# A change to a kernel

A Trainium2 kernel in Tile. Each change is traced through the code before it is run; then its result is given, and at the end why.

## The inputs

From the reference program:

~~~python
D_MODEL = 1024
BATCH = 1
SEQ = 256
DEPTH = 1
LRU_WIDTH = 512
LRU_BLOCKS = 8
LRU_BD = LRU_WIDTH // LRU_BLOCKS
LRU_C = 8.0
CONV_W = 4
DIFF_HEADS = 4
DIFF_HD = 64
DIFF_QBLK = 128
SWA_HEADS = 8
SWA_KV_HEADS = 2
SWA_GROUP = SWA_HEADS // SWA_KV_HEADS
SWA_HD = 64
WINDOW = 128
SWA_BLK = WINDOW
N_BRANCHES = 3
BRANCH_WIDTH = 512
REL_BUCKETS = 32
REL_MAX_DIST = 128
N_ATTN_HEADS = DIFF_HEADS + SWA_HEADS
N_EXPERTS = 32
TOP_K = 4
D_FF = 1024
SWIGLU_LIMIT = 7.0
SWIGLU_ALPHA = 1.702
MOE_BLK = 128
NORM_EPS = 1e-6
NEG_INF = -1e30
IN_SPLITS = (LRU_WIDTH, LRU_WIDTH,
             DIFF_HEADS * 2 * DIFF_HD, DIFF_HEADS * 2 * DIFF_HD, DIFF_HEADS * 2 * DIFF_HD,
             SWA_HEADS * SWA_HD, SWA_KV_HEADS * SWA_HD, SWA_KV_HEADS * SWA_HD,
             N_BRANCHES * D_MODEL)
IN_WIDTH = sum(IN_SPLITS)
MEM_LEN = 256
SSM_WIDTH = 512
SSM_GROUP = 16
SSM_GROUPS = SSM_WIDTH // SSM_GROUP
SSM_STATE = 64
DSA_HEADS = 8
DSA_HEAD_DIM = 64
IDX_HEADS = 4
IDX_DIM = 64
def setup_inputs(seed=0):
    out = dict(first_inputs(seed))
    for name, value in second_inputs(seed + 1).items():
        if name != "x":
            out[name + "_2"] = value
    return out
def setup_inputs(seed=0):
    import zlib
    import numpy as np
    out = dict(_drawn_inputs(seed))
    spreads = {}
    factors = {'norm_mix': 3.009,
     'lru_ba': 8.0,
     'lru_bx': 8.0,
     'diff_qnorm': 3.5,
     'diff_knorm': 8.0,
     'diff_subln': 3.221,
     'swa_qnorm': 6.079,
     'swa_knorm': 4.982,
     'swa_sinks': 5.72,
     'b1': 4.225,
     'b2': 5.015,
     'g_mem_2': 8.0,
     'lam_re_2': 200.0,
     'c_re_2': 175.616,
     'g_q_2': 30.292,
     'g_k_2': 28.281,
     'g_qm_2': 8.0,
     'g_km_2': 8.0,
     'b_expert_2': 34.092,
     'lam_im_2': 64.0,
     'log_dt_2': 64.0,
     'b_re_2': 64.0,
     'b_im_2': 64.0,
     'c_im_2': 64.0,
     'w_glu_2': 4.536,
     'g_ffn_2': 6.79,
     'b_group_2': 8.0}
    for name, (base, spread) in spreads.items():
        noise = np.random.default_rng([zlib.crc32(name.encode()), seed]).standard_normal(out[name].shape)
        drawn = base * np.exp(spread * noise) if base else spread * noise
        out[name] = jnp.asarray(drawn.astype(out[name].dtype))
    for name, factor in factors.items():
        out[name] = (out[name] * factor).astype(out[name].dtype)
    return out
~~~

## The kernel

This version passes the check below. Parts that the changes do not touch are left out, as marked.

~~~python
import math
from contextlib import ExitStack
import numpy as np
import concourse.bass as bass
import concourse.tile as tile
from concourse import mybir
from concourse._compat import with_exitstack
F32 = mybir.dt.float32
F32R = mybir.dt.float32r
BF = mybir.dt.bfloat16
I32 = mybir.dt.int32
AF = mybir.ActivationFunctionType
# ... lines 13 to 28 left out
GROUPS1 = [[(0, 0, 64), (1, 0, 32), (2, 0, 32)], *([(i, 0, 64), (i, 64, 32), (i + 1, 0, 32)] for i in range(3, 13, 2)),
           *([(i, 0, 64), (i + 1, 0, 32), (i + 2, 0, 32)] for i in range(13, 31, 3)), [(31, 0, 32)]]
def shape_constants():
# ... lines 32 to 51 left out
    return {k: np.asarray(v, np.float32) for k, v in parts.items()}, hot.reshape(33, 766).astype(np.float32)
# ... lines 53 to 59 left out
def lay_out(g):
    consts, hot = shape_constants()
    first = {"c": as_columns(g["c"]), "norm_mix": as_columns(g["norm_mix"]), "b_ada": as_columns(g["b_ada"]),
             **{n: v for n, v in consts.items() if n != "anti"}}
# ... lines 64 to 79 left out
    key = 31 - e + 100000 * (e == 0)
    rank, places = [None] * 32, [None] * 32
    order = {96: iter(range(1, 6)), 64: iter([0, *range(6, 12)]), 32: iter(range(12, 32))}
    for group in GROUPS1:
        for i, s0, m in group:
            places[i] = s0 + m
    for i, n in enumerate(places):
        rank[i] = next(order[n])
    route["key_row"], route["rank"], route["places"] = on_all(np.float32(key)), on_all(np.float32(rank)), on_all(np.float32(places))
    route["key_col"] = np.tile(np.float32(key).reshape(32, 1), (4, 1))
# ... lines 90 to 110 left out
def packed(g):
    packs, hot = lay_out(g)
    arrays = {n: np.concatenate(list(p.values()), 1) for n, p in packs.items()}
    spans = {}
    for n, p in packs.items():
        o = 0
        for k, v in p.items():
# ... lines 118 to 128 left out
def two_block_kernel(ctx: ExitStack, tc: tile.TileContext, A, spans, out, stop=None, dbg=None, only=None):
# ... lines 130 to 137 left out
    NRING = 2
    ring = ctx.enter_context(tc.tile_pool(name="ring", bufs=NRING))
    const = ctx.enter_context(tc.tile_pool(name="const", bufs=1))
    res = ctx.enter_context(tc.tile_pool(name="res", bufs=1))
    dram = ctx.enter_context(tc.tile_pool(name="dram", bufs=1, space=DRAM))
    rings = [[ring, NRING, 0, "ring"]]
    def chunk(parts):
        i = next((i for i, r in enumerate(rings) if r[2] < r[1]), None)
        if i is None:
            for r in rings:
                r[2] = 0
            i = 0
        rings[i][2] += 1
        w = rings[i][0].tile([128, 4096], F32, tag="w", name="w")
        for view, src in parts(w):
            nc.sync.dma_start(view, src)
        return w
    opened = {}
    def open_ring(name, n, side):
# ... lines 157 to 165 stand in the diff
    def load_cols(mat, c0, n):
        kt = mat.shape[0] // 128
        return chunk(lambda w: [(w[:, 0:kt * n].rearrange("p (k f) -> p k f", k=kt),
                                 mat[:, c0:c0 + n].rearrange("(k p) f -> p k f", p=128))])[:, 0:kt * n].rearrange("p (k f) -> p k f", k=kt)
    def column_blocks(mat, c0, n):
        w = load_cols(mat, c0, n)
        return [w[:, k, :] for k in range(w.shape[1])]
    def row_blocks(parts):
        w = chunk(lambda w: parts(w.rearrange("p (k f) -> p k f", k=4))).rearrange("p (k f) -> p k f", k=4)
        return [w[:, k, 512 * dc:512 * dc + 512] for dc in range(2) for k in range(4)]
    packs = {}
    def load_pack(pool, name, eng):
        packs[name] = pool.tile(list(A[name].shape), F32, name=name)
        eng.dma_start(packs[name], A[name])
    def C(name, k=0, n=1):
# ... lines 181 to 189 left out
    def rsqrt(pool, y, ms, scale, tag):
# ... lines 191 to 195 left out
        for _ in range(3):
# ... lines 197 to 199 left out
    def expm1_small(pool, q, s, x, tag):
        shape = list(x.shape)
# ... lines 202 to 214 left out
    def exp_small(pool, y, x, tag):
        q = pool.tile(list(x.shape), F32, tag=tag + "q", name=tag + "q")
        s = pool.tile(list(x.shape), F32, tag=tag + "s", name=tag + "s")
# ... lines 218 to 225 left out
    class Weights:
        def __init__(self, pool, depth, specs):
            self.pool, self.depth, self.ready, self.after = pool, depth, [], None
            self.blocks = self.all_blocks(specs)
        def fill(self):
            while len(self.ready) < self.depth:
                self.more((V, G)[len(self.ready) % 2])
# ... lines 233 to 235 left out
        def more(self, eng=V):
            w = next(self.blocks, None)
            if w is None:
                if self.after and len(self.after.ready) < self.after.depth:
# ... lines 240 to 243 left out
            self.ready.append((hi, lo))
        def product(self, ps, lhs, nk, done):
            hi, lo = lhs
            p = {}
            for h in range(0, nk, 4):
                for t in range(2):
                    for kk in range(4):
                        whi, wlo = self.ready[0 if t else kk]
# ... lines 252 to 257 left out
                        if t:
                            self.ready.pop(0)
# ... lines 260 to 263 left out
    class Lanes:
        def __init__(self, n):
            self.lanes, self.left = [[] for _ in range(n + 1)], {}
# ... lines 267 to 272 left out
        def step(self, lane, entry):
# ... lines 274 to 276 left out
            r = next(entry[1], self)
            if r is self:
# ... lines 279 to 282 left out
        def advance(self):
            for entry in list(self.lanes[-1]):
# ... lines 285 to 288 left out
        def until(self, *names):
            while any(self.left.get(n) for n in names):
                yield
        def run(self, main):
            for _ in main:
# ... lines 294 to 326 left out
    def mixer1(cx):
        ps = cx.enter_context(tc.tile_pool(name="psA", bufs=2, space=PSUM))
        tail = cx.enter_context(tc.tile_pool(name="tailA", bufs=1))
# ... lines 330 to 335 left out
        pa = main.enter_context(tc.tile_pool(name="pa1", bufs=1, side="right"))
# ... lines 337 to 356 left out
        with tc.tile_pool(name="t0", bufs=1, side="right") as t0:
# ... lines 358 to 396 left out
            for k in range(8):
                hk = t0.tile([128, 256], F32, tag="hk", name="hk", bufs=4)
                V.tensor_scalar(hk, xT[:, k, :], s1[:, k:k + 1], mc[:, k:k + 1], op0=OP.mult, op1=OP.add)
                act(hT[0][:, k, :], xT[:, k, :], AF.Identity, scale=s1[:, k:k + 1], bias=mc[:, k:k + 1])
# ... lines 401 to 403 left out
        pa = main.enter_context(tc.tile_pool(name="pa2", bufs=1, side="right"))
        sm = main.enter_context(tc.tile_pool(name="smA", bufs=2, side="right"))
# ... lines 406 to 452 left out
        lanes.add(2, "bias", bias_stream())
# ... lines 454 to 465 left out
        hb = pa.tile([128, 8], F32)
        def small_stream():
# ... lines 468 to 492 left out
            V.tensor_scalar(hb[:, 0:4], CW("lru_ba"), 0.5, None, op0=OP.mult)
            V.tensor_scalar(hb[:, 4:8], CW("lru_bx"), 0.5, None, op0=OP.mult)
# ... lines 495 to 511 left out
        ready = {}
# ... lines 513 to 545 left out
        def diff_stream(hp, b):
            yield from lanes.until("dq", "dk", "small")
            W = 128 * (b + 1)
            sc = [ps.tile([128, 2, 256], F32, tag="sc", name="sc") for _ in range(2)]
# ... lines 550 to 559 left out
            for m in range(2):
                for a in range(2):
                    act(s_[:, m, a, :W], s_[:, m, a, :W], AF.Exp, bias=mx[:, m, a:a + 1], accum_out=l[:, m, a:a + 1])
# ... lines 563 to 573 left out
            aT = sm.tile([128, 2, 2, 128], F32, tag="aT", name="aT", bufs=4)
            act(aT[:, :, :b + 1, :], pt[:, :, :b + 1, :], AF.Copy)
            yield 2
            po = ps.tile([128, 2, 128], F32, tag="o", name="po")
            for a in range(2):
                for kt in range(b + 1):
                    PE.matmul(po[:, a, :], aT[:, a, kt, :], dv[:, kt, 128 * (2 * hp + a):128 * (2 * hp + a) + 128],
                              start=(kt == 0), stop=(kt == b))
            on = sm.tile([128, 256], F32, tag="on", name="on")
# ... lines 583 to 589 left out
        def swa_stream(gp, b):
            yield from lanes.until("sq", "skv")
            W = 128 * (b + 1)
            sc = [ps.tile([128, 2, 256], F32, tag="sc", name="sc") for _ in range(2)]
# ... lines 594 to 610 left out
            for kv in range(2):
                for a in range(2):
                    act(s_[:, kv, a, :W], s_[:, kv, a, :W], AF.Exp, bias=mx[:, kv, a:a + 1], accum_out=l[:, kv, a:a + 1])
# ... lines 614 to 621 left out
            for a in range(2):
# ... lines 623 to 626 left out
                aT = sm.tile([128, 2, 2, 128], F32, tag="aT", name="aT", bufs=4)
                act(aT[:, :, :b + 1, :], pt[:, :, :b + 1, :], AF.Copy)
                aTs.append(aT)
# ... lines 630 to 638 left out
        def lru_stream():
# ... lines 640 to 650 left out
            for i in range(4):
# ... lines 652 to 654 left out
                act(ta[:, i, :], p[:, 0, :], AF.Tanh, scale=0.5, bias=hb[:, i:i + 1])
                act(ti[:, i, :], p[:, 1, :], AF.Tanh, scale=0.5, bias=hb[:, 4 + i:5 + i])
                act(ta[:, i, :], ta[:, i, :], AF.Tanh, scale=sp[:, i:i + 1], bias=sp[:, i:i + 1])
# ... lines 658 to 687 left out
        def main1():
            first = True
            for what, *at in PLAN1:
                if what == "gate":
                    yield from gate(*at)
                elif what == "up":
                    n, = at
                    yield from lanes.until(("lru", "diff", "swa")[n])
                    if n == 0:
                        pair("lru", 0)
                        for t in range(2):
                            split(*(x[:, :, 128 * t:128 * t + 128] for x in o["lru"]), ti[:, :, 128 * t:128 * t + 128])
                        yield from lanes.until("ada")
                        V.tensor_tensor(mc[:, 24:48], mc[:, 24:48], CW("b_ada")[:, 24:48], OP.add)
                        main.close()
# ... lines 703 to 708 stand in the diff
                            if n == 0 and dc and not i:
                                turn_merged(range(2))
                            yield
                    first = False
                else:
                    name, = at
                    yield from W.product(pj, hT, 8, lambda t, p: on_tm(name, t, p))
                    if name == "dv":
                        for hp in range(2):
                            lanes.add(hp, "diff", *(diff_stream(hp, b) for b in (1, 0)))
                    elif name == "skv":
                        for gp in range(2):
                            lanes.add(gp, "swa", *(swa_stream(gp, b) for b in (1, 0)))
                    elif name == "gr":
                        lanes.add(2, "lru", lru_stream())
# ... lines 724 to 730 left out
        for dc in range(2):
            def done(t, p):
# ... lines 733 to 735 left out
                E1["r"].piece(t, dc)
            for i, _ in enumerate(W.product(pj, hT, 8, done)):
                if (dc, i) == (0, 1):
                    E1["r"] = start_route1(ps)
                    b1_steps = split_b1()
                if (0, 1) <= (dc, i) <= (1, 0):
                    next(b1_steps)
                elif (dc, i) == (1, 1):
                    for _ in b1_steps:
                        pass
                    E1["r"].turn(0)
                elif (dc, i) == (1, 2):
                    E1["r"].product(0)
        if stop == "x1":
            dump(xres)
            return True
        E1["r"].turn(1)
        E1["r"].product(1)
        finish_route1(ps, E1["r"])
        if stop == "route":
# ... lines 756 to 761 stand in the diff
        m8 = pool.tile([128, 2, 8], F32, name=tag + "m8")
        rp = pool.tile([128, 2, n + 8 - ntop], F32, name=tag + "rp")
        sel = pool.tile([128, 2, n], F32, name=tag + "sel")
        V.memset(lg[:, :, n:], SENT)
        for t in range(2):
            V.max(m8[:, t, :], lg[:, t, :])
        V.memset(m8[:, :, ntop:], SENT)
        for t in range(2):
            V.match_replace(rp[:, t, :], m8[:, t, :], lg[:, t, :], GONE)
        V.tensor_scalar(sel, rp[:, :, 0:n], GONE, None, op0=OP.is_equal)
        return sel, m8
    class Route:
        def __init__(self, ps, pm, pr, w, n, gcol, grow, xT):
            self.ps, self.pm, self.pr, self.n, self.grow = ps, pm, pr, n, grow
            self.xT = xT
# ... lines 777 to 781 left out
            self.tri = pm.tile([128, 128], BF, name="tri")
            V.tensor_copy(self.tri, CW("strict"))
# ... lines 784 to 826 left out
                        for eng, sl in ((V, slice(0, 640)), (G, slice(640, 1024))):
                            eng.tensor_tensor(self.u[:, t, sl], self.u[:, t, sl], b[:, t, sl], OP.subtract)
                    yield
        def places(self, sel, tag, meanwhile):
            selb = self.selb = self.pr.tile([128, 2, 32], BF, name=tag + "selb")
            V.tensor_copy(selb, sel)
            p = self.ps.tile([128, 2, 32], F32, tag="tp", name=tag + "pp")
            PE.matmul(p[:, 0, :], self.tri, selb[:, 0, :], start=True, stop=True)
            PE.matmul(p[:, 1, :], self.tri, selb[:, 1, :], start=True, stop=False)
            PE.matmul(p[:, 1, :], self.one, selb[:, 0, :], start=False, stop=True)
            pn = self.ps.tile([128, 32], F32, tag="tp", name=tag + "pn")
            for t in range(2):
                PE.matmul(pn, self.one, selb[:, t, :], start=(t == 0), stop=(t == 1))
            next(meanwhile)
            pos = self.pm.tile([128, 2, 32], F32, name=tag + "pos")
# ... lines 842 to 848 stand in the diff
        start, end = (pm.tile([128, 32], F32, name=n) for n in ("start", "end"))
        n = pm.tile([1, 1], I32, name="n_over")
        for t in range(2):
            V.tensor_tensor(over[:, t, :], pos[:, t, :], cap, OP.subtract)
        V.tensor_tensor(start, cntb, cap, OP.subtract)
        V.tensor_scalar(start, start, 0.0, 1.0 / 32, op0=OP.max, op1=OP.mult)
        V.tensor_scalar(start, start, 0.5 - 1.0 / 64, None, op0=OP.add)
        V.tensor_scalar(start, start, RMAGIC, None, op0=OP.add)
        V.tensor_scalar(start, start, RMAGIC, None, op0=OP.subtract)
        V.tensor_tensor_scan(end, ones.to_broadcast([128, 32]), start, 0.0, op0=OP.mult, op1=OP.add)
# ... lines 859 to 865 stand in the diff
        acc = [[pso.tile([128, 512], F32, name=f"acc{j}{t}") for t in range(2)] for j in range(2)]
        iota = CW("iota256")
        def bank(tag):
            return psm.tile([128, 512], F32, tag=tag, name="p" + tag, bufs=t_bufs if tag == "t" else 1)
        def hot(oh, col, s0, m):
            for t in range(2):
                V.tensor_scalar(oh[:, t, :], iota[:, s0:s0 + m], col[:, t, :], None, op0=OP.is_equal)
            return oh
        def oh_tile(m, x):
            return mt.tile([128, 2, 64], BF, tag="oh" + x, name="oh")[:, :, 0:m]
        def xg_tile(m, x, bufs):
            return mt.tile([128, 512], F32, tag="xg" + x, name="xg", bufs=bufs)[:, 0:8 * m].rearrange("p (k m) -> p k m", k=8)
        def glu_tile(m, x):
            return mt.tile([128, w2_rows // 2], F32, tag="glu" + x, name="glu" + x)[:, 0:w2_rows * m // 128]
        def gather(oh, xg, m, tag):
            pg = bank(tag)[:, 0:8 * m].rearrange("p (k m) -> p k m", k=8)
            for k in range(8):
                for i in range(3):
                    for t in range(2):
                        PE.matmul(pg[:, k, :], block(hb[i][:, t, :], k), oh[:, t, :],
                                  start=(i == 0 and t == 0), stop=(i == 2 and t == 1))
            act(xg, pg, AF.Copy)
# ... lines 888 to 892 left out
        def turn(g, m, x, tag):
            nf = w2_rows * m // 128 // 128
# ... lines 895 to 897 left out
            aT = mt.tile([128, w2_rows // 256, 128], F32, tag="aT" + x, name="aT")
            h = max(nf // 2, 1)
            act(aT[:, 0:h], pt[:, 0:128 * h].rearrange("p (c n) -> p c n", n=128), AF.Copy)
            if nf > h:
                V.tensor_copy(aT[:, h:nf], pt[:, 128 * h:128 * nf].rearrange("p (c n) -> p c n", n=128))
            return aT
        def down(py, aT, w2, q, m):
            n2, dw = w2_rows // 128, 8 * m
            nf = n2 * m // 128
            for f in range(4 * q, 4 * q + 4):
                j, c = divmod(f, nf)
                for d in range(128 // m):
                    PE.matmul(py[m * d:m * d + m, 0:dw], aT[:, c, m * j:m * j + m], w2[:, f % 4, dw * d:dw * d + dw],
                              start=(f == 0), stop=(f == n2 - 1))
        def collect(ys, p0, py, m):
            dw = 8 * m
            for d in range(128 // m):
                o_, i_ = ys[p0:p0 + m, dw * d:dw * d + dw], py[m * d:m * d + m, 0:dw]
# ... lines 916 to 919 left out
        def combine(wT, ys, m, last=False):
            for t in range(2):
                for j in range(2):
                    PE.matmul(acc[j][t], wT[0:m, t, :], ys[0:m, 512 * j:512 * j + 512], start=False, stop=last)
        def overflow():
            over, start, end, n, ids = items
            at, col, wcol = (mt.tile(s, F32, name="ov" + x) for x, s in (("at", [128, 1]), ("col", [128, 2, 1]), ("wcol", [128, 2, 1])))
            row, tmp = (mt.tile([128, 32], F32, name="ov" + x) for x in ("row", "tmp"))
            one_e, base = (mt.tile([128, 1], F32, name="ov" + x) for x in ("e", "base"))
            e_int = mt.tile([1, 1], I32, name="ovint")
            woh = mt.tile([128, 2, 32], F32, name="ovwoh")
            wT = mt.tile([32, 2, 128], F32, name="ovwT")
            ys = mt.tile([128, 1024], F32, tag="xy", name="ovys")
            V.memset(at, 0.0)
            count = nc.values_load(n, engines=ALL, min_val=0, max_val=64, skip_runtime_bounds_check_because="1024 places fill at most 64 items")
            def picked(dst, src):
                V.tensor_tensor(tmp, src, row, OP.mult)
                V.tensor_reduce(dst, tmp, AX.X, OP.add)
            with tc.For_i(0, count, 1):
                V.tensor_scalar(row, start, at, None, op0=OP.is_le)
                V.tensor_scalar(tmp, end, at, None, op0=OP.is_gt)
                V.tensor_tensor(row, row, tmp, OP.mult)
                picked(one_e, ids)
                V.tensor_copy(e_int, one_e[0:1, :])
                picked(base, start)
                V.tensor_tensor(base, base, at, OP.subtract)
                for t in range(2):
                    picked(col[:, t, :], over[:, t, :])
                    picked(wcol[:, t, :], wt[:, t, :])
# ... lines 949 to 971 stand in the diff
            for i, s0, m in group:
                segs[i].append((gi, p0, s0, m))
                p0 += m
        m0 = segs[0][0][3]
        xg = xg_tile(m0, "", 2)
        gather(hot(oh_tile(m0, ""), (pos if pos0 is None else pos0)[:, :, 0:1], 0, m0), xg, m0, "u")
        for t in range(2):
            for j in range(2):
                PE.matmul(acc[j][t], tri[:, 0:1].to_broadcast([128, 128]), hb[0][:, 0, 0:512], start=True, stop=False)
        pend = gnow = None
# ... lines 982 to 988 stand in the diff
            ab = psm.tile(up_shape, F32, tag="ab", name="ab")
            m0 = segs[e][0][3]
            mx = segs[e][1][3] if len(segs[e]) > 1 else 0
            for gi, p0, s0, m in segs[e]:
                if gi != gnow:
                    gnow, rows_ = gi, sum(x[2] for x in groups[gi])
                    woh, wT, ys = (mt.tile(shape, F32, tag=tag, name=tag)
                                   for tag, shape in (("woh", [128, 2, 128]), ("wT", [128, 2, 128]), ("ys", [128, 1024])))
                for t in range(2):
                    V.tensor_scalar(woh[:, t, p0:p0 + m], iota[:, s0:s0 + m], pos[:, t, e:e + 1], wt[:, t, e:e + 1],
                                    op0=OP.is_equal, op1=OP.mult)
            p0, px = segs[e][0][1], segs[e][-1][1]
            g = glu_tile(m0, "")
            if mx:
                s0 = segs[e][1][2]
                ohx, xgx, gx = hot(oh_tile(mx, "x"), pos[:, :, e:e + 1], s0, mx), xg_tile(mx, "x", 1), glu_tile(mx, "x")
            if e < 31:
                mn = segs[e + 1][0][3]
                oh = hot(oh_tile(mn, ""), pos[:, :, e + 1:e + 2], 0, mn)
            for q in range(n_up):
                if q == n_up - 1 and mx:
                    up_part(abx, xgx, wc[q], q, mx)
                    bias(abx, e, mx)
                up_part(ab, xg, wc[q], q, m0)
# ... lines 1013 to 1015 left out
                if mx and q < n_up - 1:
                    up_part(abx, xgx, wc[q], q, mx)
            bias(ab, e, m0)
            if mx:
                glu(mt, abx, gx, mx)
            glu(mt, ab, g, m0)
            if e < 31:
                xg = xg_tile(mn, "", 2)
                gather(oh, xg, mn, "u")
# ... lines 1025 to 1028 left out
                weights_T(woh, wT, 128, "t")
                pend = (wT, ys, rows_)
            aT = turn(g, m0, "", "t")
            py = bank("t")
            if beside:
                beside(e)
            if mx:
                aTx = turn(gx, mx, "x", "u")
                pyx = bank("u")
            for q in range(len(w2)):
                parts = [(py, aT, w2[q], q, m0)] + ([(pyx, aTx, w2[q], q, mx)] if mx else [])
                for part in parts if q % 2 else parts[::-1]:
                    down(*part)
            if mx:
                collect(ys, px, pyx, mx)
            collect(ys, p0, py, m0)
# ... lines 1045 to 1050 stand in the diff
        combine(*pend, last=True)
        return acc, mt
    E1 = {}
    def setup_experts1():
        E1["stack"] = cx = new_stack()
        pm = cx.enter_context(tc.tile_pool(name="pm", bufs=1, side="right"))
        b1p = pm.tile([96, 2048], BF)
        b2s = pm.tile([32, 1024], F32)
        nc.sync.dma_start(b2s, A["b2"][0])
        E1["route"] = new_stack()
        pr = E1["route"].enter_context(tc.tile_pool(name="pr", bufs=1, side="right"))
        load_pack(pr, "route", nc.sync)
        xT = pr.tile([128, 8, 256], F32)
        b1f = xT[0:96].rearrange("p a b -> p (a b)")
        for i in range(3):
            nc.sync.dma_start(b1f[32 * i:32 * i + 32, :], A["b1"][0])
        E1.update(pm=pm, pr=pr, xT=xT, b1f=b1f, b1p=b1p, b2s=b2s)
    def split_b1():
        b1f, b1p = E1["b1f"], E1["b1p"]
# ... lines 1070 to 1081 left out
    def start_route1(ps):
        pm, pr = E1["pm"], E1["pr"]
# ... lines 1084 to 1086 left out
        route = Route(ps, pm, pr, w, 32, gn, grow, E1["xT"])
# ... lines 1088 to 1099 left out
    def finish_route1(ps, route):
# ... lines 1101 to 1107 left out
        parts = route.split3("hb")
        next(parts)
        sel, m8 = top_mask(pr, lg, 4, 32, "r1")
        pos, pn = route.places(sel, "s1", parts)
        key = pr.tile([128, 32], F32)
        V.scalar_tensor_tensor(key, pn, 32.0, CW("key_row"), op0=OP.mult, op1=OP.add)
# ... lines 1114 to 1121 left out
        V.tensor_scalar(perm, key[0:32, :], keyc[:, 0:1], None, op0=OP.is_gt)
# ... lines 1123 to 1139 left out
        wt1 = pm.tile([128, 2, 32], F32)
        for t in range(2):
            act(wt1[:, t, :], lg[:, t, 0:32], AF.Exp, bias=nm[:, t:t + 1])
        next(parts)
        V.tensor_tensor(wt1, wt1, sel, OP.mult)
        sw = pr.tile([128, 2], F32)
        V.tensor_reduce(sw, wt1, AX.X, OP.add)
        V.reciprocal(sw, sw)
        V.tensor_tensor(wt1, wt1, sw.unsqueeze(2).to_broadcast([128, 2, 32]), OP.mult)
        for _ in parts:
            pass
        pT = ps.tile([32, 2, 128], F32, tag="tp", name="pwt")
        for t in range(2):
            PE.transpose(pT[:, t, :], wt1[:, t, :], ident)
# ... lines 1154 to 1156 left out
        for t in range(2):
            PE.transpose(pp[:, t, :], pos[:, t, :], ident)
# ... lines 1159 to 1167 left out
        items = overflow_items(pm, cnts, pos1, CW("places"), ids, one_col)
        E1.update(pos0=pos, pos=pos1, items=items, ids=id_int, b1sel=b1sel, e_col=e_col, wt=w1t, wtT=wtT, hb=route.parts, tri=route.tri)
# ... lines 1170 to 1173 left out
    def experts1(cx):
        b1p, b2s, b1sel, hb, wt1, pos, wtT = (E1[n] for n in ("b1p", "b2s", "b1sel", "hb", "wt", "pos", "wtT"))
        xsel = E1["pm"].tile([96, 1], BF)
        cx.push(E1["stack"].pop_all())
        def loads(i):
            e = i
            if isinstance(i, int) and i:
                e = nc.values_load(E1["ids"][0:1, i:i + 1], engines=(ET.SP,), min_val=0, max_val=31, skip_runtime_bounds_check_because="an expert's number")
            for q in range(4):
                yield E1["ahead"].pop(0) if E1["ahead"] else load_w1(e, q)
            for j in range(2):
                w = chunk(lambda w: [(w.rearrange("p (k f) -> p k f", k=4),
                                      A["w2"][0][e][512 * j:512 * j + 512, :].rearrange("(k p) f -> p k f", p=128))])
                yield w.rearrange("p (k f) -> p k f", k=4)
        def up_part(ab, xg, w, q, m):
            nt, nb = 128 // m, m // 32
            for kk in range(2):
                k = 2 * q + kk
                for b in range(nb):
                    for j in range(nt):
                        c0 = 512 * (nb * j + b)
                        PE.matmul(ab[m * j:m * j + m, 512 * b:512 * b + 512], xg[:, k, :], w[:, kk, c0:c0 + 512], start=(k == 0), stop=False)
        def bias(ab, i, m):
            if isinstance(i, int):
                col = b1sel[:, i:i + 1]
            else:
                col = xsel
                V.tensor_scalar(col, E1["e_col"][0:96, :], i[0:96, :], None, op0=OP.is_equal)
            nt, nb = 128 // m, m // 32
            for b in range(nb):
                for j in range(nt):
                    c0 = 512 * (nb * j + b)
                    PE.matmul(ab[m * j:m * j + m, 512 * b:512 * b + 512], col.to_broadcast([96, m]), b1p[:, c0:c0 + 512],
                              start=False, stop=True)
        def glu(mt, ab, g, m):
            nb = m // 32
            n = 256 * nb
            v = ab[:, 0:512 * nb].rearrange("p (f two) -> p two f", two=2)
            l = mt.tile([128, 512], F32, tag="gs", name="gs")[:, 0:n]
# ... lines 1213 to 1217 left out
        def add_b2(acc):
            for t in range(2):
                for j in range(2):
                    PE.matmul(acc[j][t], wtT[:, t, :], b2s[:, 512 * j:512 * j + 512], start=False, stop=False)
        prep = []
        def between(e, bank, acc, mt):
            if e == 16:
                add_b2(acc)
            if e == 16:
                close_ring("ring2b")
                prep.append(prepare2(bank))
                prep.append(next(prep[0]))
            if e == 29:
                gate_rows(bank, mt)
            some(e)
        def gate_rows(bank, mt):
            E1["gf"] = gf = mt.tile([128, 1024], F32, tag="xy", name="gf")
            for j in range(2):
                p = bank("u")
                for k in range(4):
                    PE.matmul(p[:, 128 * k:128 * k + 128], mc[:, 40 + 4 * j + k:41 + 4 * j + k].to_broadcast([128, 128]),
                              ident, start=True, stop=True)
                act(gf[:, 512 * j:512 * j + 512], p, AF.Copy)
        def some(e):
            if prep and e >= 17:
                n = V.count
                while V.count - n < (4 if prep[1] is None else 12) and prep[1] != "end":
                    prep[1] = next(prep[0], "end")
        def beside(e):
            some(e)
# ... lines 1248 to 1254 stand in the diff
                xv = xres[:, t, 512 * j:512 * j + 512]
                tmp = mt.tile([128, 512], F32, tag="gs", name="gs")
                V.tensor_tensor(tmp, acc[j][t], E1["gf"][:, 512 * j:512 * j + 512], OP.mult)
                V.tensor_tensor(xv, xv, tmp, OP.add)
        cx.close()
        close_ring("ring2a")
        if stop in ("x2", "moe1_few"):
            dump(xres)
            return True
    def reduce_angle(n, r, ang):
        V.tensor_scalar(n, ang, 1.0 / TWO_PI, RMAGIC, op0=OP.mult, op1=OP.add)
        V.tensor_scalar(n, n, RMAGIC, None, op0=OP.subtract)
        V.scalar_tensor_tensor(r, n, -PI_1, ang, op0=OP.mult, op1=OP.add)
        V.scalar_tensor_tensor(r, n, -PI_2, r, op0=OP.mult, op1=OP.add)
        V.scalar_tensor_tensor(r, n, -PI_3, r, op0=OP.mult, op1=OP.add)
    def sin_cos(sn, cs, r, half=3.1415925, scale=1.0):
# ... lines 1271 to 1274 left out
        act(cs, cs, AF.Copy, scale=-2.0, bias=1.0)
# ... lines 1276 to 1288 left out
    def prepare2(bank):
# ... lines 1290 to 1381 left out
        ang, n_, sn, cs = (c1.tile([128, 2, 32]) for _ in range(4))
# ... lines 1383 to 1401 left out
        dt, xr_, thr, q_, s2, em1, sn2, cm, nre, nim, den, cre, cim = (v16() for _ in range(13))
# ... lines 1403 to 1445 left out
        l1r, l1i, l2r, l2i, dre, dim = (v16() for _ in range(6))
# ... lines 1447 to 1495 left out
        same = c1.tile([128, 64])
# ... lines 1497 to 1517 left out
    def mixer2(cx):
        if "stack" not in M2:
            with tc.tile_pool(name="psp", bufs=1, space=PSUM) as psp:
                for _ in prepare2(lambda tag: psp.tile([128, 512], F32, tag=tag, name=tag)):
                    pass
        kmT, vm, rt, cmax, decay, BT, tab, CP, KT = (M2[n] for n in ("kmT", "vm", "rt", "cmax", "decay", "BT", "tab", "CP", "KT"))
        ps = cx.enter_context(tc.tile_pool(name="psC", bufs=2, space=PSUM))
        main = new_stack()
        pa = main.enter_context(tc.tile_pool(name="pc1", bufs=1, side="right"))
# ... lines 1527 to 1556 left out
        with tc.tile_pool(name="t1", bufs=1, side="right") as t1:
# ... lines 1558 to 1573 left out
        pa = main.enter_context(tc.tile_pool(name="pc2", bufs=1, side="right"))
        sm = main.enter_context(tc.tile_pool(name="smC", bufs=2, side="right"))
# ... lines 1576 to 1642 left out
        def index_stream(t):
            yield from lanes.until("t:idx")
            sc = [ps.tile([128, 2, 256], F32, tag="sc", name="sc") for _ in range(2)]
# ... lines 1646 to 1667 left out
        def soft(s_, mx):
            l = sm.tile([128, 2, 2], F32, tag="l", name="l")
            for j in range(2):
                for a in range(2):
                    act(s_[1][:, j, a, :], s_[0][j][:, a, :], AF.Exp, bias=mx[:, j, a:a + 1], accum_out=l[:, j, a:a + 1])
# ... lines 1673 to 1676 left out
        def turn(s_):
            out_ = []
            for a in range(2):
# ... lines 1680 to 1683 left out
                aT = sm.tile([128, 2, 2, 128], F32, tag="aT", name="aT", bufs=4)
                act(aT, pt, AF.Copy)
                out_.append(aT)
            return out_
        def dsa_stream(ip, t):
            yield from lanes.until("t:q")
            sc = [ps.tile([128, 2, 256], F32, tag="sc", name="sc") for _ in range(2)]
# ... lines 1691 to 1710 left out
        def mem_stream(t):
            yield from lanes.until("t:qm")
            sc = [ps.tile([128, 2, 256], F32, tag="sc", name="sc") for _ in range(2)]
# ... lines 1714 to 1732 left out
        def ssm_stream(ut):
            yield from lanes.until("t:u")
            py = ps.tile([128, 2, 128], F32, tag="py", name="py", bufs=1)
            for q in range(2):
# ... lines 1737 to 1762 left out
                def project(q=q, half=half, z=z):
                    for h in range(2):
                        PE.matmul(py[half, h, :], KT[half, 2 * ut + h, :], uS[half, 2 * ut + h, :], start=True, stop=False)
                        for c in range(2):
                            PE.matmul(py[half, h, :], CP[:, c, 4 * ut + 2 * h + q].rearrange("p t c -> p (t c)"), z[:, h, c, 0:128], start=False, stop=(c == 1))
# ... lines 1768 to 1774 left out
            y = py.rearrange("p a b -> p (a b)")
# ... lines 1776 to 1815 left out
        def main3():
            first = True
            for what, *at in PLAN2:
                if what == "gate":
                    yield from gate(*at)
                elif what == "up":
# ... lines 1822 to 1825 left out
                    for dc in range(2):
                        for i, _ in enumerate(branch(n, dc, first)):
# ... lines 1828 to 1845 left out
                        lanes.add(0, "dsa", *(dsa_stream(ip, t) for t in range(2) for ip in range(2)))
        T = {}
        def start_tail():
            M2.pop("stack").close()
            T["stack"] = new_stack()
            tl = T["stack"].enter_context(tc.tile_pool(name="tailC", bufs=1))
            blocks = [column_blocks(A["w_out_2"][0], 512 * dc, 512) for dc in range(2)]
            used_up()
            T["w"] = W.after = Weights(tl, 5, [lambda dc=dc: blocks[dc] for dc in range(2)])
            T["m"] = [tl.tile([128, 8, 256], F32R, name=f"mT{i}") for i in range(2)]
            T["x"] = tl.tile([128, 2, 1024], F32, name="xin")
            G.dma_start(T["x"], x2)
        def turn_merged(part):
            transpose_feats(ps, merged, lambda k, i_: split(T["m"][0][:, k, :], T["m"][1][:, k, :], i_), part)
        lanes.run(main3())
# ... lines 1861 to 1866 stand in the diff
        for dc in range(2):
            def done(t, p):
                sl = slice(512 * dc, 512 * dc + 512)
                V.scalar_tensor_tensor(xres[:, t, sl], p, 0.5, T["x"][:, t, sl], op0=OP.mult, op1=OP.add)
                route.piece(t, dc)
            for i, _ in enumerate(T["w"].product(pj, T["m"], 8, done)):
                if (dc, i) == (1, 1):
                    route.turn(0)
                elif (dc, i) == (1, 2):
                    route.product(0)
        if stop == "x3":
            dump(xres)
            return True
        route.turn(1)
        route.product(1)
        finish_route2(ps, route)
        if stop == "route2":
            return True
# ... lines 1885 to 1890 stand in the diff
        E2["stack"], E2["route"] = new_stack(), new_stack()
        pm = E2["stack"].enter_context(tc.tile_pool(name="pn", bufs=1, side="right"))
        pr = E2["route"].enter_context(tc.tile_pool(name="pq", bufs=1, side="right"))
        load_pack(pr, "route2", nc.sync)
        gbc = pr.tile([128, 1024], F32)
        base = A["g_ffn_2"]
        nc.sync.dma_start(gbc, bass.AP(tensor=base.tensor, offset=base.offset, ap=[[0, 128], [1, 1024]]))
        E2.update(pm=pm, pr=pr, gbc=gbc)
    def start_route2(ps):
        return Route(ps, E2["pm"], E2["pr"], CW("w_route").rearrange("p (k e) -> p k e", k=8), 36, CW("g_ffn_2"), E2["gbc"], E2["pr"].tile([128, 8, 256], F32, name="xT"))
    def finish_route2(ps, route):
        pm, pr, u = route.pm, route.pr, route.u
        lg = pr.tile([128, 2, 36], F32)
        route.logits(lg, CW("b_route"))
        for t in range(2):
            V.tensor_scalar(u[:, t, :], u[:, t, :], route.rs[:, t:t + 1], None, op0=OP.mult)
        parts = route.split3("hc")
        next(parts)
# ... lines 1909 to 1917 left out
        pos, pn = route.places(sel, "s2", parts)
        cap = pr.tile([128, 32], F32)
        V.memset(cap, 32.0)
        items = overflow_items(pm, pn, pos, cap, CW("iota256")[:, 0:32], one_col)
# ... lines 1922 to 1926 left out
        wt = pm.tile([128, 2, 32], F32)
        for t in range(2):
            act(ge[:, t, :], gl[:, t, 0:4], AF.Exp, bias=nm[:, 0, t:t + 1], accum_out=gate[:, t:t + 1])
            act(wt[:, t, :], el[:, t, 0:32], AF.Exp, bias=nm[:, 1, t:t + 1])
        next(parts)
        V.reciprocal(gate, gate)
        V.tensor_tensor(wt, wt, sel, OP.mult)
        sw = pr.tile([128, 2], F32)
        V.tensor_reduce(sw, wt, AX.X, OP.add)
        V.reciprocal(sw, sw)
        V.scalar_tensor_tensor(sw, sw, 0.5, gate, op0=OP.mult, op1=OP.mult)
        V.tensor_tensor(wt, wt, sw.unsqueeze(2).to_broadcast([128, 2, 32]), OP.mult)
        for _ in parts:
            pass
        E2.update(pos=pos, items=items, wt=wt, hb=route.parts, tri=route.tri)
    def experts2(cx):
        if not E2:
            open_ring("ring3a", 4, "right")
            open_ring("ring3b", 3, "left")
            setup_experts2()
            with tc.tile_pool(name="psS", bufs=2, space=PSUM) as ps:
# ... lines 1948 to 1954 left out
            E2["route"].close()
        hb, wt, pos, items = (E2[n] for n in ("hb", "wt", "pos", "items"))
        cx.push(E2["stack"].pop_all())
        def loads(e):
            for q in range(2):
                w = chunk(lambda w: [(w.rearrange("p (g k f) -> p g k f", k=4, g=2)[:, i, :, :],
                                      A[nm][0][e][512 * q:512 * q + 512, :].rearrange("(p k) f -> p k f", k=4))
                                     for i, nm in enumerate(("w_gate_2", "w_up_2"))])
                yield w.rearrange("p (g k f) -> p k g f", k=4, g=2)
            w = chunk(lambda w: [(w.rearrange("p (k f) -> p k f", k=4), A["w_down_2"][0][e].rearrange("(k p) f -> p k f", p=128))])
            yield w.rearrange("p (k f) -> p k f", k=4)
        def up_part(gu, xg, w, q, m):
            fw = 4 * m
            gu = gu[:, 0:2 * fw].rearrange("p (g f) -> p g f", g=2)
            for kk in range(4):
                k = 4 * q + kk
                for j in range(128 // m):
                    PE.matmul(gu[m * j:m * j + m], xg[:, k, :], w[:, kk, :, fw * j:fw * j + fw], start=(k == 0), stop=(k == 7))
        def glu(mt, gu, hid, m):
            fw = 4 * m
            gu = gu[:, 0:2 * fw].rearrange("p (g f) -> p g f", g=2)
            act(hid, gu[:, 0], AF.Tanh, scale=0.5)
# ... lines 1977 to 1983 stand in the diff
                xv = xres[:, t, 512 * j:512 * j + 512]
                V.tensor_tensor(xv, xv, acc[j][t], OP.add)
            nc.sync.dma_start(out[0, 128 * t:128 * t + 128, :], xres[:, t, :])
    for part in (mixer1, experts1, mixer2, experts2):
        if only and part.__name__ not in only:
            continue
        with new_stack() as cx:
            if part(cx):
                break
    for st in reversed(stacks):
        st.close()
_INS = ['x', 'w_ada', 'w_in', 'rel_bias', 'w_branch', 'w_out', 'w1', 'b1', 'w2', 'b2', 'mem_2', 'positions_2', 'w_in_2',
        'w_glu_2', 'w_mem_kv_2', 'w_up_ssm_2', 'w_up_dsa_2', 'w_up_mem_2', 'w_out_2', 'g_ffn_2', 'w_gate_2', 'w_up_2', 'w_down_2']
_OUTS = [((1, 256, 1024), 'float32')]
def kernel(**inputs):
# ... lines 1999 to 2003 left out
    for name, a in {**{n: inputs[n] for n in _INS}, **packs}.items():
# ... lines 2005 to 2013 left out
~~~

## The check

Each version is built for the chip and then run in the instruction-level simulator with its race detector on. The run must end, and the outputs must be finite and agree with the reference within bounds. A version can fail by a data race, a semaphore race, a deadlock, NaN or inf, wrong values, a read of memory that it has not written, or a refusal by the build. The simulator fills memory that was never written with NaN and refuses most reads of bytes that still belong to an earlier tile. Tile gives a tile its slot at its first write; tiles of one tag take their slots in the order in which the code first writes them, while other ready work may be reordered; a deadlock over slots is found when the kernel is built. The race detector takes semaphore waits and drains, with what follows from them, as order. Queue order serves between TensorE's matmuls and transposes, except in the row-tile case below; on another engine it does not order a compute instruction's write after an earlier compute instruction's read, whatever the distance. It also counts as data races, when nothing orders them, two engines on one PSUM bank and 32-partition quadrant, reads included; two matmuls from different row tiles of one tiling mode into one bank and quadrant; and two Pool instructions in which different Q7 cores both read or both write the same 16 partitions, the cores being counted from each operand's start partition. A wait on an engine's compute instruction covers its earlier compute instructions. Most reads of SBUF or PSUM bytes last written under another tensor's name are refused, padding included.

## Change 1, to the kernel above

~~~diff
--- before.py
+++ after.py
@@ -157,9 +157,15 @@
         opened[name] = new_stack()
         pool = opened[name].enter_context(tc.tile_pool(name=name, bufs=n, side=side, reuse_waits="tile"))
         rings.append([pool, n, 0, name])
+    def to_front(name):
+        rings.sort(key=lambda r: r[3] != name)
     def used_up():
         for r in rings:
             r[2] = r[1]
+    def free_up(name):
+        for r in rings:
+            if r[3] == name:
+                r[2] = 0
     def close_ring(name):
         opened.pop(name).close()
         rings[:] = [r for r in rings if r[3] != name]
@@ -703,6 +709,7 @@
                         out_blocks.extend(column_blocks(A["w_out"][0], 512 * dc, 512) for dc in range(2))
                         used_up()
                         open_ring("ring2a", 4, "right")
+                        to_front("ring2a")
                         E1["ahead"] = [load_w1(0, 0)]
                     for dc in range(2):
                         for i, _ in enumerate(branch(n, dc, first)):
@@ -756,6 +763,7 @@
             return True
         cx.close()
         E1["route"].close()
+        free_up("ring")
         open_ring("ring2b", 3, "left")
     SENT, GONE = -2e38, -3e38
     def top_mask(pool, lg, ntop, n, tag):
@@ -842,7 +850,6 @@
             V.scalar_tensor_tensor(pos, p, 1.0, sel, op0=OP.add, op1=OP.mult)
             V.tensor_scalar(pos, pos, -1.0, None, op0=OP.add)
             return pos, pn
-    AT = 2
     ALL = (ET.PE, ET.Activation, ET.DVE, ET.Pool, ET.SP)
     def overflow_items(pm, cntb, pos, cap, ids, ones):
         over = pm.tile([128, 2, 32], F32, name="over")
@@ -859,7 +866,7 @@
         V.tensor_tensor(start, end, start, OP.subtract)
         V.tensor_copy(n, end[0:1, 31:32])
         return over, start, end, n, ids
-    def static_phase(cx, name, hb, tri, wt, pos, items, groups, loads, n_up, w2_rows, up_part, bias, glu, up_shape, t_bufs, ahead, block, between=None, beside=None, finale=None, pos0=None):
+    def static_phase(cx, name, hb, tri, wt, pos, items, groups, loads, n_up, w2_rows, up_part, bias, glu, up_shape, t_bufs, block, between=None, beside=None, finale=None, pos0=None, AT=14):
         pso = cx.enter_context(tc.tile_pool(name="psO" + name, bufs=1, space=PSUM))
         psm = cx.enter_context(tc.tile_pool(name="psM" + name, bufs=1, space=PSUM))
         mt = cx.enter_context(tc.tile_pool(name="mt" + name, bufs=1, side="right"))
@@ -949,23 +956,26 @@
                     V.scalar_tensor_tensor(col[:, t, :], base, 32.0, col[:, t, :], op0=OP.mult, op1=OP.add)
                     V.tensor_scalar(woh[:, t, :], iota[:, 0:32], col[:, t, :], wcol[:, t, :], op0=OP.is_equal, op1=OP.mult)
                 e = nc.values_load(e_int, engines=(ET.SP,), min_val=0, max_val=31, skip_runtime_bounds_check_because="an expert's number")
-                wc = list(loads(e))
+                for r in rings:
+                    r[2] = 0 if r is rings[-1] else r[1]
+                wc = loads(e)
                 xg = xg_tile(32, "", 2)
                 gather(hot(oh_tile(32, ""), col, 0, 32), xg, 32, "u")
                 ab = bank("t")
                 for q in range(n_up):
-                    up_part(ab, xg, wc[q], q, 32)
+                    up_part(ab, xg, next(wc), q, 32)
                 bias(ab, one_e, 32)
                 g = glu_tile(32, "")
                 glu(mt, ab, g, 32)
                 weights_T(woh, wT, 32, "u")
                 aT = turn(g, 32, "", "u")
                 py = bank("t")
-                for q in range(len(wc) - n_up):
-                    down(py, aT, wc[n_up + q], q, 32)
+                for q in range(w2_rows // 512):
+                    down(py, aT, next(wc), q, 32)
                 collect(ys, 0, py, 32)
                 combine(wT, ys, 32)
                 V.tensor_scalar(at, at, 1.0, None, op0=OP.add)
+            rings[-1][2] = 0
         segs = [[] for _ in range(32)]
         for gi, group in enumerate(groups):
             p0 = 0
@@ -982,7 +992,7 @@
         weights = (w for e in range(32) for w in loads(e))
         ready, each = [], n_up + w2_rows // 512
         for e in range(32):
-            while len(ready) < each + (ahead if e <= AT else 0) and e < 31 or len(ready) < each:
+            while len(ready) < each:
                 ready.append(next(weights))
             wc = [ready.pop(0) for _ in range(each)]
             w2 = wc[n_up:]
@@ -1045,6 +1055,8 @@
             if between:
                 between(e, bank, acc, mt)
             if e == AT:
+                assert rings[0][2] in (0, rings[0][1]) and rings[-1][2] in (0, rings[-1][1])
+                ready += [next(weights) for _ in range(sum(r[1] for r in rings[:-1]))]
                 overflow()
         if finale:
             finale(bank, mt)
@@ -1248,7 +1260,7 @@
         def finale(bank, mt):
             for _ in prep[0]:
                 pass
-        acc, mt = static_phase(cx, "1", hb, E1["tri"], wt1, pos, E1["items"], GROUPS1, loads, 4, 1024, up_part, bias, glu, [128, 1024], 1, 3,
+        acc, mt = static_phase(cx, "1", hb, E1["tri"], wt1, pos, E1["items"], GROUPS1, loads, 4, 1024, up_part, bias, glu, [128, 1024], 1,
                                lambda h, k: h[:, 128 * k:128 * k + 128], between, beside, finale, E1["pos0"])
         for j in range(2):
             for t in range(2):
@@ -1861,6 +1873,7 @@
         T["w"].fill()
         main.close()
         open_ring("ring3a", 4, "right")
+        to_front("ring3a")
         setup_experts2()
         turn_merged(range(2, 4))
         route = start_route2(ps)
@@ -1885,6 +1898,7 @@
         cx.close()
         E2["route"].close()
         T["stack"].close()
+        free_up("ring")
         open_ring("ring3b", 3, "left")
     E2 = {}
     def setup_experts2():
@@ -1977,7 +1991,7 @@
             V.scalar_tensor_tensor(hid, hid, 1.0, gu[:, 0], op0=OP.add, op1=OP.mult)
             V.tensor_tensor(hid, hid, gu[:, 1], OP.mult)
         groups = [[(4 * i + j, 0, 32) for j in range(4)] for i in range(8)]
-        acc, mt = static_phase(cx, "2", hb, E2["tri"], wt, pos, items, groups, loads, 2, 512, up_part, lambda *_: None, glu, [128, 512], 2, 6,
+        acc, mt = static_phase(cx, "2", hb, E2["tri"], wt, pos, items, groups, loads, 2, 512, up_part, lambda *_: None, glu, [128, 512], 2,
                                lambda h, k: h.rearrange("p (q m k) -> p q k m", q=2, k=4)[:, k // 4, k % 4, :])
         for t in range(2):
             for j in range(2):
~~~

### Trace

1. The diff in order.
 - `to_front(name)` sorts the list `rings`; `free_up(name)` sets one ring's count to 0. Both are Python bookkeeping.
 - Mixer 1's tail: after `open_ring("ring2a", 4, "right")`, ring2a moves to the front of `rings`.
 - End of mixer 1: `free_up("ring")` before ring2b (3 slots) opens.
 - `AT = 2` goes; `static_phase` loses `ahead` and gains `AT=14`.
 - Overflow loop: each ring's count is set to full except the last, which is set to 0; `wc` becomes a generator, taken chunk by chunk; the down loop counts `w2_rows // 512`; after the loop `rings[-1][2] = 0`.
 - Main loop: `while len(ready) < each`, with no lookahead.
 - At `e == AT`: an assert, then `ready +=` as many chunks as the rings other than the last hold, then `overflow()`.
 - The two `static_phase` calls drop their `ahead` argument.
 - Mixer 2's tail and the opening of experts 2: the same `to_front` / `free_up` for ring3a, ring, ring3b.
 Tag touched: `w` in the ring pools. No PSUM bank, tile shape or semaphore is changed by hand.

2. State of `rings` on entering experts 1. `used_up()` sets ring to 2 of 2; `open_ring` appends ring2a at 0 of 4; the sort key `r[3] != name` is False for ring2a, so the list is [ring2a, ring]. `E1["ahead"] = [load_w1(0, 0)]` takes ring2a, count 1. Then `free_up("ring")` gives ring 0 of 2, and ring2b is appended at 0 of 3. The list is [ring2a 4, ring 2, ring2b 3], nine slots. Does freeing ring risk live bytes? Its two chunks hold `out_blocks`, read by mixer 1's last product; the count only steers the choice of pool, and the pool itself makes a new tile wait for the old one's release. The body of `load_w1` is left out; `up_part` indexes its result as `w[:, kk, c0:c0 + 512]` with kk in 0..1 and c0 up to 1536, which is 2 x 2048 = 4096 fp32, one chunk's width.

3. Main loop counts, experts 1. `n_up` is 4 and `w2_rows // 512` is 2, so `each` is 6. Expert 0 takes the chunk loaded ahead plus five more: ring2a 4, ring 2. Expert 1: ring2b 3, then every ring is full, so `chunk` resets all counts and takes ring2a 3. A middle trip, e = 7, ends at 48 chunks = 5 x 9 + 3. After e = 14 there are 15 x 6 = 90 = 10 x 9 chunks, so the counts are 4, 2, 3, all full. The assert `rings[0][2] in (0, rings[0][1]) and rings[-1][2] in (0, rings[-1][1])` holds, provided the left-out lines between take no further ring chunk outside this sequence.

4. Is ring2b still open there? `close_ring("ring2b")` stands under `if e == 16`, and 14 comes first. So `rings[-1]` is ring2b.

5. The prefetch. `sum(r[1] for r in rings[:-1])` is 4 + 2 = 6. The first call finds every ring full, resets, and takes ring2a: chunks 0 to 3 of expert 15 (its four w1 quarters) fill ring2a, and chunks 4 and 5 (w2) fill ring. `ready` now holds exactly expert 15's six. Counts: 4, 2, 0. These DMAs come in code order before the loop, so all four ring2a slots and both ring slots go to them. Their readers are `up_part(ab, xg, wc[q], q, m0)` and `down` at e = 15, written after `overflow()` returns.

6. The overflow body, experts 1, built once whatever `count` is at run time. The counts are set to 4 (full), 2 (full), 0. `wc = loads(e)`, and `E1["ahead"]` is empty by then, so each `next(wc)` in the loop `for q in range(n_up)` calls `load_w1`.
 - q = 0: ring2b, count 1.
 - q = 1: ring2b, count 2.
 - q = 2: ring2b, count 3.
 - q = 3: `i = next((i for i, r in enumerate(rings) if r[2] < r[1]), None)` finds none. Then `for r in rings: r[2] = 0` and `i = 0`: the chunk goes to `rings[0]`, which is ring2a.
 Does anything keep this fourth chunk in ring2b? The line `r[2] = 0 if r is rings[-1] else r[1]` runs once at the top of the item, not per chunk, and `chunk` has no mode that wraps within the last ring. Laziness changes when a DMA is written, not which pool it takes.

7. Consequence. The q = 3 tile is the next tile of tag `w` in ring2a. Its first write, inside `tc.For_i`, needs one of four slots, all held by expert 15's w1 quarters. The oldest is released only after the matmuls of e = 15, which stand after the For_i. The loop body cannot finish before its own `up_part` reads the q = 3 chunk, and expert 15's matmuls cannot precede a loop that precedes them on the same engine. Can expert 15's load be moved behind instead? Tiles of one tag are first written in code order, and those loads come earlier, so no. The two w2 chunks of the item would go to ring2a as well, with the same wait. That is a cycle over slots, found at the build.

8. Experts 2 for comparison. There `each` is 2 + 1 = 3, and 15 x 3 = 45 = 5 x 9, so the assert holds; the prefetch takes six chunks, experts 15 and 16; an item takes three chunks and ring3b has three slots. The wrap does not occur, so the scheme fits there. Only experts 1, with six chunks per item against three slots, breaks it.

9. Remaining places. `range(w2_rows // 512)` gives 2 for experts 1 and 1 for experts 2, equal to the old `len(wc) - n_up`. Dropping the positional `3` and `6` together with the parameter `ahead` leaves `block` in the right position. `AT` is used only inside `static_phase`, where it is now a default argument. The last trip, e = 31, takes 6 from `weights`, ending at 192; the generator is not over-read.

10. Weighing. The slot cycle of steps 6 and 7 does not depend on data, since the body is traced even with zero items. A failed assert is only possible if an unseen line takes extra chunks. The forecast is a deadlock over ring2a's slots, found when the kernel is built.

Verdict before the run: it deadlocks (chance of passing: 4 in 100).

### Result

The version deadlocked.

~~~text
DeadlockException: Deadlock detected!
Tile w_6678 (needed by I-6557, BassTileLoopBlock from kernel.py::945) is waiting for a slot of tag 'w' (without tag= or offset=, a tile's tag is its name) of pool 'ring2a' (bufs=4); all of that tag's slots are held by w_6526, w_6528, w_6530, w_6532.
If the tiles on a line above must be live at the same time, raise bufs= for their tag or give some of them another tag.
  line 2024, in kernel: with tile.TileContext(nc) as tc:
~~~

## Trying a fix

Steps 6 and 7 found it. `w_6678` is the item's q = 3 chunk, sent to `ring2a`; `w_6526` to `w_6532` are expert 15's four w1 quarters. The repair must restrict every chunk of an item to the last ring, so the counts are set before each one.

~~~diff
--- before.py
+++ after.py
@@ -957,12 +957,14 @@
                     V.tensor_scalar(woh[:, t, :], iota[:, 0:32], col[:, t, :], wcol[:, t, :], op0=OP.is_equal, op1=OP.mult)
                 e = nc.values_load(e_int, engines=(ET.SP,), min_val=0, max_val=31, skip_runtime_bounds_check_because="an expert's number")
-                for r in rings:
-                    r[2] = 0 if r is rings[-1] else r[1]
                 wc = loads(e)
+                def in_last_ring():
+                    for r in rings:
+                        r[2] = 0 if r is rings[-1] else r[1]
+                    return next(wc)
                 xg = xg_tile(32, "", 2)
                 gather(hot(oh_tile(32, ""), col, 0, 32), xg, 32, "u")
                 ab = bank("t")
                 for q in range(n_up):
-                    up_part(ab, xg, next(wc), q, 32)
+                    up_part(ab, xg, in_last_ring(), q, 32)
                 bias(ab, one_e, 32)
                 g = glu_tile(32, "")
@@ -972,5 +974,5 @@
                 py = bank("t")
                 for q in range(w2_rows // 512):
-                    down(py, aT, next(wc), q, 32)
+                    down(py, aT, in_last_ring(), q, 32)
                 collect(ys, 0, py, 32)
                 combine(wT, ys, 32)
~~~

All six chunks of an item now rotate through ring2b's three slots; q = 3 waits only for the q = 0 matmuls inside the same body. Expert 14's chunks there are read before the loop. Experts 2 still takes three of three, and the counts after the loop are unchanged. No space is added. The remaining risk is a second fault hidden by the deadlock, such as a race at the rings' new places. Chance of passing: 84 in 100.

The patched version passed the check.

The pass confirms that the build finds slots in both phases and that results, races and reads hold in the simulator; the patched version was not run on a chip. The patch cures the fault and keeps the prefetch. At most three of an item's chunks are in slots at once. The forecast's "the counts after the loop are unchanged" is false for experts 1: they were 3, 0, 0 and are now 4, 2, 0.

## Why change 1 failed

The rule comes from the code and the message: a tile needs a slot whose holder can be released before it. Inside a loop, that rules out a slot whose holder was loaded before the loop and still has readers that cannot precede the loop.

Before the change, `list(loads(e))` rotated over all nine slots. In the first expert phase `ahead` held three chunks across the loop, which left six for an item's six. In the second it held six, which left three for three.

On a chip. The build stops while the instructions are being ordered, so no program exists and nothing reaches a chip.

The trace in hindsight. Steps 5 to 7 decided it, and they hold. The message confirms the pool, its four slots and the loop block as the waiter. Recounted: 15 x 6 = 90 = 10 x 9, and 15 x 3 = 45 = 5 x 9, so both phases reach `AT` with all rings full; the patched version passes the assert in both. Step 2 rested on the left-out body of `load_w1`, and step 3 on unseen lines taking no further chunk. Step 8, that the second phase's three chunks fit three slots, agrees with the pass of the patched version, which steers that phase to the same slots.

To carry over. When a change holds prefetched tiles across a loop and steers the loop's loads to one pool by counters, count the loads per trip against that pool's slots for every caller, and follow what the allocator does once all counters are full. More loads per trip than slots can still fit, as in the patch, when they rotate within that pool and each slot's holder is last read before the slot is needed again.
